# A change to a kernel

A Trainium2 kernel in raw Bass. Each change is traced through the code before it is run; then its result is given, and at the end why.

## The inputs

From the reference program:

~~~python
D_MODEL = 1024
BATCH = 1
SEQ = 512
DEPTH = 2
GRID_W = 64
CTX_LEN = 256
N_MIXERS = 2
N_MLA_LAYERS = (DEPTH + 1) // 2
N_GDN_LAYERS = DEPTH // 2
DEEPNORM_ALPHA = (2.0 * DEPTH) ** 0.25
DEEPNORM_BETA = (8.0 * DEPTH) ** -0.25
N_MOD = 6
LN_EPS = 1e-5
RMS_EPS = 1e-6
MLA_HEADS = D_MODEL // 128
MLA_Q_RANK = D_MODEL // 2
MLA_KV_RANK = D_MODEL // 4
MLA_NOPE = 128
MLA_ROPE = 64
MLA_V = 128
MLA_IN_W = MLA_Q_RANK + MLA_KV_RANK + MLA_ROPE
MLA_SCALE = (MLA_NOPE + MLA_ROPE) ** -0.5
Q_BLOCK = 128
ROPE_THETA = 10000.0
GDN_K_HEADS = D_MODEL // 128
GDN_V_HEADS = 2 * GDN_K_HEADS
GDN_DK = 128
GDN_DV = 128
GDN_KW = GDN_K_HEADS * GDN_DK
GDN_VW = GDN_V_HEADS * GDN_DV
GDN_QKV_W = 2 * GDN_KW + GDN_VW
GDN_IN_W = GDN_QKV_W + GDN_VW + 4 * GDN_V_HEADS
GDN_CONV = 5
CHUNK = 64
D_FF = int(math.ceil(8 * D_MODEL / 3 / 256)) * 256
N_MIXERS_2 = 3
EXPAND = 2
E_WIDTH = EXPAND * D_MODEL
HEAD_DIM = 128
N_Q_HEADS = E_WIDTH // HEAD_DIM
N_KV_HEADS = max(1, N_Q_HEADS // 4)
def setup_inputs(seed=0):
    out = dict(first_inputs(seed))
    for name, value in second_inputs(seed + 1).items():
        if name != "x":
            out[name + "_2"] = value
    return out
def setup_inputs(seed=0):
    import zlib
    import numpy as np
    out = dict(_drawn_inputs(seed))
    spreads = {}
    factors = {'ctx': 3.332,
     'b_mod': 6.288,
     'ln1_b': 4.061,
     'ln2_b': 3.774,
     'mla_q_norm': 8.0,
     'mla_kv_norm': 8.0,
     'gdn_norm': 8.0,
     'ctx_2': 8.0,
     'c_ctx_2': 5.061,
     'ada_b_2': 8.0,
     'attn_w_in_2': 2.947,
     'attn_sink_2': 8.0,
     's5_w_in_2': 4.284,
     's5_lam_re_2': 64.0,
     's5_lam_im_2': 64.0,
     's5_log_step_2': 64.0,
     's5_b_re_2': 64.0,
     's5_b_im_2': 64.0,
     's5_c_re_2': 64.0,
     's5_c_im_2': 64.0,
     's5_d_2': 4.739,
     's5_glu_w_2': 8.0,
     's5_glu_b_2': 64.0}
    for name, (base, spread) in spreads.items():
        noise = np.random.default_rng([zlib.crc32(name.encode()), seed]).standard_normal(out[name].shape)
        drawn = base * np.exp(spread * noise) if base else spread * noise
        out[name] = jnp.asarray(drawn.astype(out[name].dtype))
    for name, factor in factors.items():
        out[name] = (out[name] * factor).astype(out[name].dtype)
    return out
~~~

## The kernel

This version passes the check below. Parts that the changes do not touch are left out, as marked.

~~~python
import numpy as np
import concourse.bass as bass
from concourse import mybir
F32 = mybir.dt.float32
ACT = mybir.ActivationFunctionType
ALU = mybir.AluOpType
AX = mybir.AxisListType
D = 1024
LAT, CTX = 512, 256
T = LAT + CTX
KD = D // 128
GRID_W = 64
# ... lines 13 to 41 left out
class Core:
    def __init__(self, nc, ins):
# ... lines 44 to 53 left out
        self.ident = f("ident", 128)
# ... lines 55 to 61 left out
        self.P = nc.alloc_psum_tensor("P", [128, 4, 1024], F32)
# ... lines 63 to 282 left out
def dense_seven(c, name, x, n, act, sums, parts, vec=None, act_frees=True, pool=None, mods=None, late=None, head=None,
# ... lines 284 to 304 left out
    bank = lambda s, j, h: c.P[:, 2 * s + j, 512 * h:512 * h + n]
    landed = lambda g, s: (g - s) * 8 + 16 * ((at + s) // 2 + 1)
    with nc.Block() as block:
# ... lines 308 to 412 left out
        def _(dve):
# ... lines 414 to 417 left out
            def sums_of(g, s, first):
# ... lines 419 to 424 left out
                if fresh:
                    if head:
                        dve.wait_ge(head.arrive, KD)
                    elif ready:
# ... lines 429 to 484 left out
def dense_big(c, name, x, n, act, sums, parts, three, vec=None, pool=None, mods=None, ready=None, start=None):
# ... lines 486 to 505 left out
    bank = lambda g, j, h: c.P[:, 2 * (g % 2) + j, 512 * h:512 * h + n]
    tile_in = lambda t: 16 * ((at + t) // 2 + 1)
    with nc.Block() as block:
# ... lines 509 to 597 left out
        def _(dve):
# ... lines 599 to 611 left out
            for g in range(groups):
# ... lines 613 to 615 left out
                elif ready:
# ... lines 617 to 791 left out
def attention(c, name, rounds, per, window, q, k, v, out, at, scale, rope=None, sink=None, pool_work=None):
# ... lines 793 to 801 left out
    for i in range(rounds):
        for j in range(per):
            for t in range(T // 128):
                if t >= LAT // 128:
                    tiles = [4, 5]
                elif window:
# ... lines 808 to 812 left out
    S = [c.P[:, 0, :], c.P[:, 1, :]]
# ... lines 814 to 822 left out
    with nc.Block() as block:
# ... lines 824 to 839 left out
        def _(pe):
# ... lines 841 to 854 left out
            def flip(n):
# ... lines 856 to 858 left out
                for b in range(width(n) // 128):
                    last = nc.tensor.transpose(TP[:, b * 128:b * 128 + 128], prob[n % slots][:, b * 128:b * 128 + 128], c.ident[:, :])
                last.then_inc(sem["turned"], 1)
            def value(n):
                i, j, t, tiles = units[n]
                pe.wait_ge(sem["probT"], n + 1)
                if n >= 2:
                    pe.wait_ge(sem["ocopied"], n - 1)
                for b, key in enumerate(tiles):
                    last = nc.tensor.matmul(O[n % 2], v(i, j, key), probT[:, n % 2, b * 128:b * 128 + 128],
                                            start=b == 0, stop=b == len(tiles) - 1)
                last.then_inc(sem["o"], 1)
            for n in range(U + ahead):
# ... lines 872 to 875 left out
                if n >= ahead:
                    value(n - ahead)
# ... lines 878 to 962 left out
def gdn_prepare(c, qkv, cols, at):
# ... lines 964 to 967 left out
    N = 6 * 32
# ... lines 969 to 979 left out
    PF = c.P[:, :, :].rearrange("p a b -> p (a b)")
# ... lines 981 to 984 left out
    S = lambda name: c.sem("gdnprep_" + name)
    landed, mask_in, squared, summed, logged, rooted, scaled, copied, mid, sd, sa, sp_ = (
        S(n) for n in ("landed", "mask_in", "squared", "summed", "logged", "rooted", "scaled", "copied", "mid", "dve", "act", "pe"))
# ... lines 988 to 1111 left out
def gdn_heads(c, qkv, cols, at, gain):
# ... lines 1113 to 1121 left out
    S, R, VW, VN = (cut(u, 3072 + 512 * n, 512).rearrange("p (d v n) -> p d v n", d=2, v=2) for n in range(4))
# ... lines 1123 to 1147 left out
    PF = c.P[:, :, :].rearrange("p a b -> p (a b)")
    bank = lambda n, w=512, o=0: PF[:, 512 * n + o:512 * n + o + w]
    PV = PF[:, 0:1536].rearrange("p (v x) -> p v x", v=2)
# ... lines 1151 to 1161 left out
    vt, vt_k, kt, kt_k, gram, gram_k, gta, gtd, dd, dex, ntd = (
        sem(n) for n in ("vt", "vt_kept", "kt", "kt_kept", "gram", "gram_kept", "gt_act", "gt_dve", "d", "d_exp", "nt"))
# ... lines 1164 to 1182 left out
    value = lambda i, v, t: qkv[:, 16 + 2 * i + v, 128 * t:128 * t + 128]
# ... lines 1184 to 1188 left out
    with nc.Block() as block:
# ... lines 1190 to 1224 left out
        def _(sp):
# ... lines 1226 to 1246 left out
            for n, (i, s) in enumerate(order):
                if s == 0:
                    sp.wait_ge(kt_k, i + 1)
                    sp.dma_start(c.gdn["kt"][i], flat(KT[i % 2])).then_inc(kt_out[i % 2], 16)
                sp.wait_ge(ntd, n + 1)
                if s >= 2:
                    m = 4 * i + s - 2
                    sp.dma_start(c.gdn["at"][i, s - 2], AT[m % 4].rearrange("p d v n -> p (d v n)")).then_inc(at_out[m % 4], 16)
                if n == 47:
                    for m in range(3):
                        load_at(m)
                if s % 3 == 2:
                    keep_half(n // 3)
                if (i, s) == (5, 1):
                    sp.wait_ge(zeroed, 1)
                    fin_load(sp, 0)
                elif (i, s) == (6, 1):
                    fin_load(sp, 1)
                elif (i, s) == (6, 2):
                    load_kt(0)
            load_kt(1)
            for n, (i, s) in enumerate(order):
                hh = n // 3
                if s % 3 == 0 and 1 <= hh < 15:
                    diag_load(sp, hh + 1)
                if s >= 2 and 4 * i + s + 1 < 32:
                    load_at(4 * i + s + 1)
                if s % 3 == 1 and hh + 2 < 16:
                    fin_load(sp, hh + 2)
                if s == 5 and i + 2 < HEADS:
                    load_kt(i + 2)
            sp.wait_ge(f6, 16)
            sp.dma_start(c.h[:, :, 0:LAT], c.spill[:, :, 0:LAT]).then_inc(h_back, 16)
            sp.wait_ge(kept_o, 2 * HEADS)
            c.prefetch(sp, "gdn_ba")
            sp.wait_ge(h_back, 16)
        @block.gpsimd
        def _(pool):
            P_ = nc.gpsimd
            P_.memset(XT[0].rearrange("p d s v n -> p (d s v n)"), 0.0)
            P_.memset(XT[1].rearrange("p d s v n -> p (d s v n)"), 0.0)
            for n in range(3):
                P_.memset(cut(H, 1536 * n, 1536), 0.0)
            P_.memset(cut(ring, 4352, 768), 0.0)
            P_.memset(cut(u, 5376, 768), 0.0).then_inc(zeroed, 1)
            pool.wait_ge(zeroed, 1)
            def load(i):
                for h in range(2):
                    pool.wait_ge(ntw[2 * i + h], 80)
                if i >= 2:
                    pool.wait_ge(xw[i - 2], 32)
                pool.dma_start(NB[i % 2].rearrange("p r c -> p (r c)"), c.gdn["nb"][i].rearrange("h d u b n -> (h d u b) n")
                               ).then_inc(nb_in[i], 16)
            count = [0]
            def step(ins):
                ins.then_inc(chain, 1)
                count[0] += 1
                pool.wait_ge(chain, count[0])
            load(0)
            for i in range(HEADS):
                x = NB[i % 2]
                pool.wait_ge(nb_in[i], 16)
                for j in range(1, 31):
                    n = 31 - j
                    y = prod[:, 0:n * j].rearrange("p (r c) -> p r c", r=n)
                    step(P_.tensor_tensor(y, x[:, j + 1:32, j:j + 1].broadcast_to([96, n, j]),
                                          x[:, j:j + 1, 0:j].broadcast_to([96, n, j]), ALU.mult))
                    step(P_.tensor_tensor(x[:, j + 1:32, 0:j], x[:, j + 1:32, 0:j], y, ALU.add))
                    if j == 16 and i + 1 < HEADS:
                        load(i + 1)
                    if (i, j) == (1, 14):
                        diag_load(pool, 0)
                    elif (i, j) == (2, 6):
                        diag_load(pool, 1)
                step(P_.memset(x.rearrange("p r c -> p (r c)")[:, 0:1024:33], 1.0))
                if i:
                    pool.wait_ge(xw[i - 1], 32)
                step(P_.tensor_copy(XTR, x.rearrange("p r c -> p c r")))
                for k, of in (("xa", x), ("xb", XTR)):
                    pool.dma_start(c.gdn[k][i].rearrange("h d u b n -> (h d u b) n"), of.rearrange("p r c -> p (r c)")).then_inc(xw[i], 16)
            pool.wait_ge(xw[HEADS - 1], 32)
# ... lines 1328 to 1340 stand in the diff
                    last = nc.tensor.transpose(PK[:, 128 * t:128 * t + 128], qkv[:, 8 + i, 128 * t:128 * t + 128], c.ident[:, :])
                last.then_inc(kt, 1)
            def grams(i):
                pe.wait_ge(vt_k, 2 * i + 2)
                for t in range(6):
                    keys = qkv[:, 8 + i, 128 * t:128 * t + 128]
                    last = mm(PG[:, t, 0, :], keys, keys, start=True, stop=True)
                    if t < 4:
                        last = mm(PG[:, t, 1, :], keys, qkv[:, i, 128 * t:128 * t + 128], start=True, stop=True)
                last.then_inc(gram, 1)
            def decays(n):
                pe.wait_ge(gta, n + 1)
                pe.wait_ge(gtd, n + 1)
                if n >= 3:
                    pe.wait_ge(made, n - 2)
                for d in range(2):
                    last = mm(PD(n)[:, d, :], tri[:, 1 - d, :], GT[n % 4][:, d].rearrange("p v n -> p (v n)"), start=True, stop=True)
                last.then_inc(dd, 1)
            def blocks32(hh):
                n, F = hh % 2, place(hh)
                if hh:
                    pe.wait_ge(fy_k, hh)
                pe.wait_ge(fin_in[n], 288 * (hh // 2 + 1))
                for k in range(6):
                    for b in range(4):
                        to = of32(b)
                        last = mm(F[to, 32 * k:32 * k + 32], near[n][:, k, to], x_lead[n][:, k, :], start=True, stop=True)
                last.then_inc(f5, 1)
            def blocks64(hh):
                n, F = hh % 2, place(hh)
                x = XT[n]
                pe.wait_ge(f5_k, hh + 1)
                pe.wait_ge((xt_in if hh >= 2 else xt_first)[n], 128 * max(1, hh // 2))
                for k in range(6):
                    for b in range(4):
                        to = of32(b)
                        mm(F[to, 32 * k:32 * k + 32], V5[:, k, to], x_tail[n][:, k, :], start=True, stop=True)
                for k in range(6):
                    for d in range(2):
                        of, ahead = of32(1 + d), of32(3 * d)
                        last = mm(F[of, 192 + 32 * k:224 + 32 * k], six(x[:, d])[:, k, of], V5[:, k, ahead], start=True, stop=True)
                last.then_inc(fx, 1)
            def cross64(hh):
                n, F = hh % 2, place(hh)
                pe.wait_ge(fx_k, hh + 1)
                for k in range(6):
                    for to in (hi, lo):
                        last = mm(F[to, 64 * k:64 * k + 64], far[n][:, k, to], X5[n][:, k, :], start=True, stop=True)
                last.then_inc(f6, 1)
            def whole(hh):
                x, F = XT[hh % 2], place(hh)
                pe.wait_ge(f6_k, hh + 1)
                for k in range(6):
                    for d, (of, to) in enumerate(((hi, lo), (lo, hi))):
                        last = mm(F[to, 64 * k:64 * k + 64], V6[:, d, k, :], six(x[:, d])[:, k, of], start=True, stop=True)
                last.then_inc(fy, 1)
            def outward(i, v):
                pe.wait_ge(unit, i + 1)
                pe.wait_ge(oq, 8 * min(i + 2, HEADS))
                if i == HEADS - 1:
                    pe.wait_ge(kept_o, 2 * i - 1 + v)
# ... lines 1402 to 1415 stand in the diff
                        pe.wait_ge(gram_k, HEADS)
                        blocks32(0)
                    elif s == 3:
                        blocks64(0)
                    elif s == 4:
                        cross64(0)
                    elif s == 5:
                        whole(0)
            pe.wait_ge(made, 48)
            def values(n, d):
                i, s = order[n]
                if s:
                    pe.wait_ge(r, per5(i, s - 1, d))
                for v in range(2):
                    last = mm(PB[d][:, 128 * v:128 * v + 128], XT[n // 3 % 2][:, d, n % 3, v, :],
                              R[:, d, v, :] if s else value(i, v, chunk[d][s]), start=True, stop=True)
                last.then_inc(vn, 1)
            def asked(n, d):
                i, s = order[n]
                m, t = 4 * i + s - 2, chunk[d][s]
                if m >= 2:
                    pe.wait_ge(oq, 2 * (m - 1))
                if i >= 2 and d == 0 and s < 4:
                    pe.wait_ge(kept_o, 2 * (i - 2) + s - 1)
                mm(PQ(m, d), qkv[:, i, 128 * t:128 * t + 128], S[:, d].rearrange("p v n -> p (v n)"), start=True, stop=True).then_inc(qs, 1)
            def grow(n, d):
                i, s = order[n]
                pe.wait_ge(vw, per5(i, s, d))
                mm(PA[d][:, 256:512], KT[i % 2][:, chunk[d][s], :], VW[:, d].rearrange("p v n -> p (v n)"), start=True, stop=True
                   ).then_inc(sn, 1)
            for n, (i, s) in enumerate(order):
                hh, k3 = n // 3, n % 3
                if s:
                    for d in range(2):
                        pe.wait_ge(st, per5(i, s - 1, d))
                        t = chunk[d][s]
                        mm(PA[d][:, 0:256], qkv[:, 8 + i, 128 * t:128 * t + 128], S[:, d].rearrange("p v n -> p (v n)"),
                           start=True, stop=True).then_inc(ks, 1)
                if hh + 1 < 16:
                    (blocks32, blocks64, whole)[k3](hh + 1)
                if k3 == 0:
                    pe.wait_ge(fy_k, hh + 1)
                if s == 0:
                    pe.wait_ge(kt_in[i % 2], 16 * (i // 2 + 1))
                values(n, 0)
                if s >= 2:
                    asked(n, 0)
                values(n, 1)
                if s < 5:
                    grow(n, 0)
                if s >= 2:
                    asked(n, 1)
                if s < 5:
                    grow(n, 1)
                if s >= 2:
                    m = 4 * i + s - 2
                    pe.wait_ge(at_in[m % 4], 16 * (m // 4 + 1))
                    if m:
                        pe.wait_ge(oav, 2 * m)
                    for d in range(2):
                        pe.wait_ge(vc, per4(i, s - 2, d))
                        for v in range(2):
                            last = mm(PO(d)[:, 128 * v:128 * v + 128], AT_in[m % 4][:, d, v, :], VN[:, d, v, :], start=True, stop=True)
                        last.then_inc(av, 1)
                if s == 1 and i >= 2:
                    outward(i - 2, 0)
                    outward(i - 2, 1)
                if k3 == 1 and hh + 1 < 16:
                    cross64(hh + 1)
            for i in range(HEADS - 2, HEADS):
                for v in range(2):
                    outward(i, v)
        @block.scalar
        def _(act):
            copy = lambda o, x, **k: nc.scalar.activation(o, x, ACT.Copy, **k)
            def grown(n):
                i, s = order[n]
                if n >= 4:
                    act.wait_ge(dd, n - 3)
                for d, v in ((0, 0), (0, 1), (1, 0)):
                    last = nc.scalar.activation(GT[n % 4][:, d, v, :], strict[:, 1 - d, :], ACT.Identity, scale=col(i, 5, s, d, v),
# ... lines 1497 to 1504 stand in the diff
                if i >= 2:
                    act.wait_ge(kt_out[i % 2], 16 * (i // 2))
                copy(flat(KT[i % 2]), PK).then_inc(kt_k, 1)
            def decayed(n):
                i, s = order[n]
                act.wait_ge(dd, n + 1)
                nc.scalar.activation(bank(5 + n % 3), bank(5 + n % 3), ACT.Exp).then_inc(dex, 1)
            def keep32(hh):
                F = place(hh)
                act.wait_ge(f5, hh + 1)
                got = mats(F[:, 0:192], 32)
                for b in range(4):
                    last = copy(V5[of32(b), :, of32(b ^ 1)], got[of32(b)])
                last.then_inc(f5_k, 1)
            def keep64(hh):
                x, F = XT[hh % 2], place(hh)
                act.wait_ge(fx, hh + 1)
                got = mats(F[:, 0:192], 32)
                for e in range(2):
                    ev, od = of32(2 * e), of32(2 * e + 1)
                    for d, (to, at_) in enumerate(((ev, od), (od, ev))):
                        copy(six(x[to, d])[:, :, at_], got[to])
                got = mats(F[:, 192:384], 32)
                copy(X5[hh % 2][32:64, :, 0:32], got[32:64])
                copy(X5[hh % 2][64:96, :, 32:64], got[64:96]).then_inc(fx_k, 1)
            def keep_cross(hh):
                F = place(hh)
                act.wait_ge(f6, hh + 1)
                got = mats(F[:, 0:384], 64)
                copy(V6[hi, 0], got[hi])
                copy(V6[lo, 1], got[lo]).then_inc(f6_k, 1)
            def keep_whole(hh):
                x, F = XT[hh % 2], place(hh)
                act.wait_ge(fy, hh + 1)
                got = mats(F[:, 0:384], 64)
                copy(six(x[lo, 0])[:, :, hi], got[lo])
                copy(six(x[hi, 1])[:, :, lo], got[hi]).then_inc(fy_k, 1)
            value_in(0, 0)
            value_in(0, 1)
            key_in(0)
            for n in range(3):
                grown(n)
            for n, (i, s) in enumerate(order):
                if n + 3 < 48:
                    grown(n + 3)
                decayed(n)
                if i + 1 < HEADS:
                    if s in (2, 3):
                        value_in(i + 1, s - 2)
                    elif s == 4:
                        key_in(i + 1)
                elif s == 2:
                    keep32(0)
                elif s == 3:
                    keep64(0)
                elif s == 4:
                    keep_cross(0)
                elif s == 5:
                    keep_whole(0)
            def squares(i, which):
                act.wait_ge(oav, per4(i, 3, 1))
                if i:
                    act.wait_ge(mean, i)
                for t in which:
                    for v in range(2):
                        if t or v or i:
                            act.wait_ge(msq, 8 * i + 2 * t + v)
                        nc.scalar.activation(junk, o_sum[i % 2][:, t, v, :], ACT.Square, accum_out=ms[:, 2 * t + v:2 * t + v + 1]
                                             ).then_inc(msq, 1)
            def outward(i, v):
                act.wait_ge(turn_o, 2 * i + v + 1)
                copy(qkv[:, 16 + 2 * i + v, 0:LAT], bank(4 + v), scale=gain).then_inc(kept_o, 1)
            act.wait_ge(ntw[14], 80)
            for n, (i, s) in enumerate(order):
                hh, k3 = n // 3, n % 3
                if n == 2:
                    act.wait_ge(ntw[15], 80)
                if k3 == 2 and hh + 1 < 16:
                    keep_cross(hh + 1)
                for d in range(2):
# ... lines 1585 to 1597 left out
                if i:
                    if s == 2:
                        squares(i - 1, (0,))
                    elif s == 3:
                        squares(i - 1, (1, 2))
                    elif s == 4:
                        squares(i - 1, (3,))
                    elif s == 5:
# ... lines 1606 to 1616 left out
        def _(dve):
# ... lines 1618 to 1693 left out
            for n, (i, s) in enumerate(order):
                if n == 3:
                    dve.wait_ge(ntw[15], 80)
                if s:
                    for d in range(2):
                        dve.wait_ge(ks, per5(i, s - 1, d))
                        for v in range(2):
                            last = stt(out=R[:, d, v, :], in0=PA[d][:, 128 * v:128 * v + 128], scalar=col(i, 1, s, d, v),
                                       in1=value(i, v, chunk[d][s]), op0=ALU.mult, op1=ALU.add)
# ... lines 1703 to 1719 left out
                elif i >= 2 and s == 0:
# ... lines 1721 to 1814 left out
def s5_mixer(c):
# ... lines 1816 to 1844 left out
    both = stat[:, 512:768].rearrange("p (r a n) -> p r a n", r=2, a=2)
# ... lines 1846 to 1849 left out
    bank = lambda n: c.P[:, n // 2, 512 * (n % 2):512 * (n % 2) + 512]
    apart = [c.tmp[:, :, :, :].rearrange("p a b c -> p (a b c)")[:, 1024 * n:1024 * n + 1024].rearrange("p (r q e s) -> p r q e s", r=2, q=4, e=2)
             for n in range(3)]
    S = lambda name: c.sem("s5_" + name)
    parted, cleared, apart_used = S("parted"), S("cleared"), S("apart_used")
    spilled, const, skipped, in_kept, b_done, b_kept, chain, reloaded = (
        S(n) for n in ("spilled", "const", "skipped", "in_kept", "b_done", "b_kept", "chain", "reloaded"))
# ... lines 1857 to 1882 left out
    with nc.Block() as block:
# ... lines 1884 to 1982 left out
        def _(pe):
            def project(g):
# ... lines 1985 to 1988 left out
                elif g == 5:
                    pe.wait_ge(b_kept, 8)
                elif g >= 2:
# ... lines 1992 to 2016 left out
            def kernels(b):
# ... lines 2018 to 2035 left out
                nc.tensor.matmul(to[:, 112:128], c.ident[:, :], skip[:, b, :], start=False, stop=True, skip_group_check=True
# ... lines 2037 to 2241 left out
    before = [sum(len(mod_conds(m)) for m in range(lo, n)) for n in range(lo, hi + 1)]
# ... lines 2243 to 2258 left out
class ModStream:
# ... lines 2260 to 2265 left out
    def load(self, sp, g):
# ... lines 2267 to 2269 left out
        for e in range(self.each):
            if not isinstance(g, int) or g:
                sp.wait_ge(self.made, g * (2 * self.each) + (2 * e + 2 - 2 * self.each))
            elif e and self.hold is not None:
# ... lines 2274 to 2304 left out
def opening(c, lat, k_rope):
# ... lines 2306 to 2318 left out
    N, K = 128, S5_POW
# ... lines 2320 to 2328 left out
    step, grow, w3, turns, hi, lo, w8 = (take(N) for _ in range(7))
# ... lines 2330 to 2338 left out
    S = lambda name: c.sem("open_" + name)
# ... lines 2340 to 2348 left out
    with nc.Block() as block:
# ... lines 2350 to 2387 left out
        def _(pe):
# ... lines 2389 to 2423 left out
            for n in range(4):
                if n >= 2:
                    pe.wait_ge(turned_k, n - 1)
                for m in range(4 * n, 4 * n + 4):
                    last = nc.tensor.transpose(c.P[:, 1, 512 * (n % 2) + 128 * (m % 4):512 * (n % 2) + 128 * (m % 4) + 128],
                                               fsel[:, m // 2, m % 2, :], c.ident[:, :])
                last.then_inc(pe_done, 1)
        @block.scalar
        def _(act):
            act.dma_start(c.vec[:, :], ins["vecs"]).then_inc(vecs_in, 16)
            act.dma_start(c.ident[:, :], ins["ident"]).then_inc(consts, 16)
# ... lines 2435 to 2481 left out
        def _(dve):
# ... lines 2483 to 2514 left out
            step_(ts(turns, w3, MAGIC, -MAGIC, ALU.add, ALU.add))
            step_(tt(turns, w3, turns, ALU.subtract))
            step_(ts(hi, turns, 3.0 * 2.0 ** 10, -3.0 * 2.0 ** 10, ALU.add, ALU.add))
            tt(lo, turns, hi, ALU.subtract)
# ... lines 2519 to 2578 left out
def program(nc, ins, out):
    c = Core(nc, ins)
    P = c.P
# ... lines 2582 to 2587 left out
    def residual(name, x, gate, conds, segs, pool=None, mods=None, back=None, sums=None, parts=None, three=None):
# ... lines 2589 to 2624 left out
        elif sums:
# ... lines 2626 to 2855 left out
def constants():
    i = np.arange(128)
    out = {"ones": np.ones((128, 128)), "ident": np.eye(128)}
# ... lines 2859 to 2862 left out
    before, after, open_ = np.where(b >= a, 0, -1e30), np.where(b <= a, 0, -1e30), np.zeros((128, 128))
# ... lines 2864 to 2931 left out
~~~

## The check

Each version is built for the chip and then run in the instruction-level simulator with its race detector on. The run must end, and the outputs must be finite and agree with the reference within bounds. A version can fail by a data race, a semaphore race, a deadlock, NaN or inf, wrong values, a read of memory that it has not written, or a refusal by the build. The simulator fills memory that was never written with NaN and refuses most reads of bytes that still belong to an earlier tile.

## Change 1, to the kernel above

~~~diff
--- before.py
+++ after.py
@@ -1328,13 +1328,13 @@
         @block.tensor
         def _(pe):
             mm = nc.tensor.matmul
-            def turns(i):
+            def turn_values(i, v):
                 if i:
                     pe.wait_ge(gram_k, i)
-                for v in range(2):
-                    for t in range(6):
-                        last = nc.tensor.transpose(PV[:, v, 128 * t:128 * t + 128], value(i, v, t), c.ident[:, :])
+                for t in range(6):
+                    last = nc.tensor.transpose(PV[:, v, 128 * t:128 * t + 128], value(i, v, t), c.ident[:, :])
                 last.then_inc(vt, 1)
+            def turn_keys(i):
                 if i:
                     pe.wait_ge(kt_k, i)
                 for t in range(6):
@@ -1402,14 +1402,18 @@
                 for t in range(4):
                     last = nc.tensor.transpose(bank(4 + v, 128, 128 * t), o_sum[i % 2][:, t, v, :], c.ident[:, :])
                 last.then_inc(turn_o, 1)
-            turns(0)
+            turn_values(0, 0)
+            turn_values(0, 1)
+            turn_keys(0)
             grams(0)
             for i in range(HEADS):
                 for s in range(GDN_STEPS):
                     decays(6 * i + s)
                     if i + 1 < HEADS:
-                        if s == 2:
-                            turns(i + 1)
+                        if s in (2, 3):
+                            turn_values(i + 1, s - 2)
+                        elif s == 4:
+                            turn_keys(i + 1)
                         elif s == 5:
                             grams(i + 1)
                     elif s == 2:
@@ -1497,8 +1501,7 @@
                                                 bias=col(i, 0, s, d, v))
                 last.then_inc(gta, 1)
             def value_in(i, v):
-                if v == 0:
-                    act.wait_ge(vt, i + 1)
+                act.wait_ge(vt, 2 * i + v + 1)
                 copy(qkv[:, 16 + 2 * i + v, :], PV[:, v, :]).then_inc(vt_k, 1)
             def key_in(i):
                 act.wait_ge(kt, i + 1)
~~~

### Trace

1. The diff, hunk by hunk.
 - Hunk 1 splits PE's `turns(i)` into `turn_values(i, v)` and `turn_keys(i)`. `turn_values` does six transposes into `PV[:, v, ...]` and one `vt` increment per v, behind `gram_k`. `turn_keys` does the transposes into `PK`, with the `kt_k` wait and the `kt` increment.
 - Hunk 2 changes the calls. Head 0 makes the three calls back to back. Head i+1 gets v=0 at s=2, v=1 at s=3, the keys at s=4, and the grams still at s=5.
 - Hunk 3 changes ACT's `value_in`, which now waits `vt >= 2 * i + v + 1` for both v.

2. Hunk 1, counts of `vt`. Each head used to add 1 and now adds 2, at the end of v=0 and of v=1.
 - Head 0: after v=0 vt is 1, after v=1 it is 2. `value_in(0, 0)` waits 1 and `value_in(0, 1)` waits 2.
 - Head 4: increments 9 and 10, waits 9 and 10.
 - Head 7: increments 15 and 16, waits 15 and 16.
 PE is the only printed incrementer, and its matmuls complete in program order, so the increment on the last transpose covers the five before it. Counts agree.

3. Hunk 1, addresses of the halves. `PF` flattens `P` `[128, 4, 1024]` to 4096 fp32 columns, and `bank = lambda n ...: PF[:, 512 * n ...]` gives eight banks of 512. `PV = PF[:, 0:1536].rearrange("p (v x) -> p v x", v=2)` gives x = 768.
 - v=0 is columns 0 to 767: all of bank 0, and columns 512 to 767 of bank 1.
 - v=1 is columns 768 to 1535: columns 768 to 1023 of bank 1, and all of bank 2.
 In bytes the halves are disjoint, yet bank 1 belongs to both. Transposes t=0 (768:896) and t=1 (896:1024) of v=1 write bank 1; transposes t=4 and t=5 of v=0 also write it.

4. Question: can PE be writing v=1 while ACT reads v=0? Head 0 by hand, PE side:
 - `turn_values(0, 0)`: `if i:` is false, so there is no wait; six transposes, vt becomes 1.
 - `turn_values(0, 1)`: no wait either; its first transpose writes columns 768:896 at once.
 ACT side: `value_in(0, 0)` passes `act.wait_ge(vt, 1)` and issues `copy(qkv[:, 16, :], PV[:, 0, :])`, which reads columns 0:768, bank 1 included.
 The copy's own completion signal is `vt_k`. PE next waits on that in `grams(0)`, as `pe.wait_ge(vt_k, 2 * i + 2)`, which stands after both value turns and `turn_keys(0)`. So nothing orders transposes t=0 and t=1 of v=1 against the ACT read.

5. Did the old form have this exposure? The old `turns(0)` issued all twelve transposes before its single vt increment, so ACT's v=0 read began only after bank 1 had been finished. The wait `if v == 0: act.wait_ge(vt, i + 1)` therefore covered both halves. The early increment is what removes that order.

6. Does it count, with no byte in common? The Trainium skill's PSUM page says that TensorE writing while ScalarE reads one bank in the same 32-partition quadrant raises `PSUM_COLLISION`, even at disjoint columns, and that colliding readers mostly get wrong data. It adds that hardware neither arbitrates nor stalls. Both accesses span all 128 partitions, so all four quadrants are shared. The suspicion holds.

7. Timing for head 0. PE goes straight on, while ACT streams 768 columns at one per cycle and reaches bank 1 only after column 511. PE's two bank-1 transposes follow the increment directly. Whether the cycles meet exactly depends on latencies, but no semaphore separates the pair on any schedule.

8. Hunk 2, a middle trip, i=3 with turns for head 4. At n=20 (s=2) PE does `decays(20)`, then `turn_values(4, 0)` behind `gram_k >= 4`; vt becomes 9. At n=21 (s=3) it does `decays(21)`, then `turn_values(4, 1)`. Does `decays(21)` wait for ACT's copy of v=0?
 - It waits `gta >= 22`. `grown(21)` is issued by ACT at its n=18, before `value_in(4, 0)` at n=20.
 - It waits `gtd >= 22` and `made >= 19`. Their increments are in left-out lines; `made` at 19 concerns an earlier unit than 20, and no printed line makes either follow ACT's copy at n=20.
 `gram_k >= 4` is already met. So the order is absent on the printed lines here too, though the gap is longer in time. Last such turn, head 7 at i=6: the same pattern at n=38 and n=39. Head 0 does not depend on this.

9. Writes of SBUF. ACT's `copy(qkv[:, 16 + 2 * i + v, :], ...)` overwrites the tile that PE reads through `value(i, v, t)`. For v=0 ACT writes index 16+2i while PE reads 17+2i, which is disjoint. For v=1 the vt wait follows all six reads. SBUF is clean.

10. `turn_keys`. It keeps `kt_k >= i` before rewriting `PK`, and `key_in` keeps `kt >= i + 1`. One `kt` increment per head, eight in all, matches. Its columns are in a left-out line, so no bank claim is made for `PK`.

11. Deadlock check. PE's `grams(i + 1)` at s=5 needs `vt_k` at 2(i+1)+2. ACT issues the two `value_in` at s=2 and s=3, after `decayed(n)` for those n, which need `dd` from `decays(n)`, issued by PE just before each turn. `key_in(i + 1)` at ACT's s=4 needs the `kt` of PE's s=4, which follows `decays(6i+4)`. No printed cycle appears. For i = 7 the `elif s == 2` branch, `blocks32(0)` onward, is untouched, since the outer `if i + 1 < HEADS` still guards it.

12. The `gram_k` wait, kept in both v calls, protects `PG` as before. The grams wait for both value copies before reuse. The first transpose's clearing of written-bits in bank 1 changes no data of v=0.

13. Weighing. Counts, SBUF hazards and progress close. The fault is at the very start of the tensor block: PE's transposes for `PV[:, 1]` into bank 1 stand unordered against ACT's copy of `PV[:, 0]`, which reads the same bank. A race detector that treats bank sharing as a conflict should report it at head 0, ahead of any numeric effect. Forecast: a data race in the form of a PSUM bank conflict.

Verdict before the run: it fails with a data race (chance of passing: 8 in 100).

### Result

The version failed with a data race.

~~~text
PsumBankConflict: PSUM bank conflict (core 0): Activation READ(P) and the earlier PE WRITE(P) both use PSUM bank 1, partitions 0-31, and nothing orders them: the earlier instruction is PE instruction #2497 and engine Activation is only synchronized with PE instructions through #2495.
Prior Instruction I-9524 :  PE Matmult out=[dt.float32@P_set+896:[[4096, 128], [1, 128]]] in=[dt.float32@ident_set:[[128, 128], [1, 128]], dt.float32@area_set+13184:[[29262, 128], [1, 128]]] start_tensor_calc=True stop_tensor_calc=True is_transpose=True tile_size=(128, 128) tile_position=(0, 0) 
Current Instruction I-12556 : ACT Activation wait:S[gdn_vt_235]>=1 out=[dt.float32@area_set+12288:[[29262, 128], [1, 768]]] in=[dt.float32@P_set:[[4096, 128], [1, 768]], 0, 1, 0] func=ActivationFunctionType.Copy  update:S[gdn_vt_kept_236]++1
~~~

## Trying a fix

Step 4 found it: ACT's `vt` >= 1 copy of `P` columns 0 to 767 reads bank 1 and is ordered through PE #2495. PE #2497, t=1 of v=1, writes `P_set+896` there without waiting for `vt_k`. Step 8 shows the same gap for later heads.

~~~diff
--- before.py
+++ after.py
@@ -1330,4 +1330,6 @@
             mm = nc.tensor.matmul
             def turn_values(i, v):
+                if v:
+                    pe.wait_ge(vt_k, 2 * i + 1)
                 if i:
                     pe.wait_ge(gram_k, i)
~~~

The v=1 turn now starts only after the v=0 copy, whose `vt_k` increment is number 2i+1, for every head. That copy needs only the earlier v=0 turn and, for later heads, `decays` already issued, so no cycle appears. Increment 2i+2 follows this wait through `vt`, so the count is not racy. The remaining risk is another bank or count conflict in the left-out lines, such as `PK`'s columns; it looks small. Chance of passing: 90 in 100.

The patched version passed the check.

The run confirms that the added wait removes the conflict without a deadlock in the simulator; the patched version was not run on a chip. It cures the fault and keeps the split, but gives up overlap of bank 2's transposes (t=2 to 5) with the copy. The wait could stand before t=0 and t=1, issued last; no run here tried that. The forecast's "needs only" is false: ACT first passes waits such as `kt_out` in earlier `key_in` calls.

## Why change 1 failed

The deciding rule is in the Trainium skill's PSUM page: a TensorE write and a ScalarE read on one bank and quadrant at once collide, even at disjoint columns. Before the change the single `vt` increment after all twelve transposes kept ACT out until PE had finished writing `PV`. A chip would be harmed wherever the accesses overlap: the page reports an error status and mostly wrong data for colliding reads.

The trace in hindsight. Steps 3 to 6 decided it: the shared bank 1, the missing wait before v=1, and the disjoint-column rule. Those steps hold.

Step 8 rested partly on left-out lines for `gtd` and `made`. The failing run stopped at head 0, so it did not test the later heads. The patched version gives every v=1 turn a wait, which closes step 8's exposure too, and its run went through all heads.

Step 10 left the columns of `PK` open, and the passing run reported no conflict there. That run bears out the counts and the progress argued in steps 2 and 11 for the simulator only.

To carry over. When one completion increment over a PSUM region is split into two, divide the region's fp32 column bounds, counted from the start of PSUM, by 512: a half that ends inside a bank leaves the producer's next part and the consumer's copy sharing that bank. Where they also share a quadrant, the next part's writes to that bank must be ordered against the copy: after it by a wait, or before the increment that releases it.
